# A change to a kernel

A Trainium2 kernel in raw Bass. Each change is traced through the code before it is run; then its result is given, and at the end why.

## The inputs

From the reference program:

~~~python
D_MODEL = 1024
BATCH = 1
SEQ = 256
DEPTH = 2
DEC_BATCH = 1
DEC_SEQ = 64
PAST_LEN = 512
CHUNK = 64
QBLOCK = 128
HEAD_DIM = 64
GROUP_WIDTH = D_MODEL // 4
N_GH = GROUP_WIDTH // HEAD_DIM
RMS_EPS = 1e-6
ROPE_THETA = 10000.0
LRU_WIDTH = GROUP_WIDTH
LRU_BLOCKS = N_GH
LRU_BLOCK = LRU_WIDTH // LRU_BLOCKS
CONV_W = 4
LRU_C = 8.0
MLA_HEADS = N_GH
MLA_Q_RANK = GROUP_WIDTH
MLA_KV_RANK = GROUP_WIDTH // 2
MLA_NOPE = HEAD_DIM
MLA_ROPE = HEAD_DIM // 2
MLA_V = HEAD_DIM
RET_HEADS = N_GH
RET_DK = HEAD_DIM
RET_DV = HEAD_DIM
MLSTM_HEADS = N_GH
MLSTM_DK = HEAD_DIM
MLSTM_DV = HEAD_DIM
FFN_HIDDEN = -(-8 * D_MODEL // (3 * 256)) * 256
IN_SIZES = (LRU_WIDTH, LRU_WIDTH,
            MLA_Q_RANK, MLA_KV_RANK, MLA_ROPE,
            RET_HEADS * RET_DK, RET_HEADS * RET_DK, RET_HEADS * RET_DV, RET_HEADS * RET_DV,
            MLSTM_HEADS * MLSTM_DK, MLSTM_HEADS * MLSTM_DK, MLSTM_HEADS * MLSTM_DV, MLSTM_HEADS * MLSTM_DV,
            2 * MLSTM_HEADS)
~~~

The reference program's inputs, by name, type and shape:

~~~text
x_prompt: float32 [1, 256, 1024]
x_sample: float32 [1, 64, 1024]
cache_mla_ckv: float32 [2, 1, 512, 128]
cache_mla_krope: float32 [2, 1, 512, 32]
state_lru_h: float32 [2, 1, 256]
state_lru_conv: float32 [2, 1, 3, 256]
state_ret: float32 [2, 1, 4, 64, 64]
state_mlstm_C: float32 [2, 1, 4, 64, 64]
state_mlstm_n: float32 [2, 1, 4, 64]
state_mlstm_m: float32 [2, 1, 4]
norm_mix: float32 [2, 1024]
w_in: float32 [2, 1024, 2984]
lru_conv_w: float32 [2, 4, 256]
lru_conv_b: float32 [2, 256]
lru_wa: float32 [2, 4, 64, 64]
lru_ba: float32 [2, 256]
lru_wx: float32 [2, 4, 64, 64]
lru_bx: float32 [2, 256]
lru_lambda: float32 [2, 256]
mla_q_norm: float32 [2, 256]
mla_wq_b: float32 [2, 256, 384]
mla_qn_norm: float32 [2, 64]
mla_qr_norm: float32 [2, 32]
mla_kv_norm: float32 [2, 128]
mla_kr_norm: float32 [2, 32]
mla_wkv_b: float32 [2, 128, 512]
mla_kn_norm: float32 [2, 64]
mlstm_b_if: float32 [2, 8]
out_norm: float32 [2, 1024]
w_out: float32 [2, 1024, 1024]
norm_ffn: float32 [2, 1024]
w_gu: float32 [2, 1024, 5632]
w_down: float32 [2, 2816, 1024]
~~~

## The kernel

This version passes the check below. Parts that the changes do not touch are left out, as marked.

~~~python
from contextlib import ExitStack
import numpy as np
import concourse.bass as bass
from concourse import mybir
ALU = mybir.AluOpType
ACT = mybir.ActivationFunctionType
AX = mybir.AxisListType
F32 = mybir.dt.float32
P = 128
D = 1024
KT = D // P
SEQ, DEC, PAST = 256, 64, 512
DEPTH = 2
T = SEQ + DEC
TP = 384
NT = TP // P
G = 256
H, HD = 4, 64
# ... lines 19 to 22 left out
FFN = 2816
FT = FFN // P
# ... lines 25 to 30 left out
KTILES = 7
# ... lines 32 to 36 left out
SIG_MIN = -43.0
# ... lines 38 to 41 left out
SLOT = KT * 256
# ... lines 43 to 49 stand in the diff
def constants():
    parts, at, n = [], {}, 0
# ... lines 52 to 55 left out
        at[name] = (n, a.shape[1])
# ... lines 57 to 85 left out
ROWS = {}
# ... lines 87 to 95 left out
def layer_uses():
    u = [("cpT", (2,)), ("ms1", (3,))]
    u += [(f"kv{i}", (i + 1,)) for i in range(3, KTILES)]
    dense = [0]
    def d(*names):
# ... lines 101 to 111 stand in the diff
        u += [(f"ds{h}", (2 + h % 2,)), (f"do{h}", (6 + h % 2,))]
    d("rq0", "rq1", "rk0", "rk1")
    fill = [("rv1",), ("rvt0", "lx0", "rvt1"), ("lx1",), ("rg0",)]
# ... lines 115 to 142 left out
def weight_chunks():
# ... lines 144 to 148 left out
    c += [(f"f{j}", "w_gu", P * j, P) for j in range(FT)]
    c += [(f"y{q}_{r}", "w_down", 256 * q, r) for q in range(4) for r in range(3)]
    return c
# ... lines 152 to 158 stand in the diff
LAST_USE.update({f"y{q}_2": f"yc{q}" for q in range(NQ)})
def build(nc, I, O):
    with ExitStack() as ctx:
        def sb(name, shape):
            return ctx.enter_context(nc.sbuf_tensor(name, shape, F32))
        sems = {}
        def sem(name):
            if name not in sems:
                sems[name] = ctx.enter_context(nc.semaphore(name))
            return sems[name]
        ring = sb("ring", [P, SLOTS, SLOT])
        cst = sb("cst", [P, NCONST])
        _, cat = constants()
        def C(name, rows=P):
            a, n = cat[name]
            return cst[0:rows, a:a + n]
        ident = C("ident")
        xT = sb("xT", [P, KT, T])
        hT = sb("hT", [P, KT, TP])
        mixT = sb("mixT", [P, KT, T])
# ... lines 179 to 184 left out
        lamt = sb("lamt", [P, 4, DEPTH * 2])
# ... lines 186 to 195 left out
        m0 = sb("m0", [H, DEPTH])
# ... lines 197 to 207 left out
        u34 = view(FT * T + 6 * T, T)
        p1c = view(FT * T + 7 * T, T).rearrange("p (j n) -> p j n", j=2)
        u2 = view(FT * T + 8 * T, HT)
# ... lines 211 to 247 left out
        WORK = 10770
        work = sb("work", [P, WORK])
        wk = 0
# ... lines 251 to 257 left out
        qh = part(H, T)
        kf = part(2, TP)
        raw = part(4, T)
        raws = [raw[:, n, :] for n in range(4)]
# ... lines 262 to 272 stand in the diff
        a3 = work[:, MSLOTS * 3 * 512:MSLOTS * 3 * 512 + (FT // 2) * 3 * HT].rearrange("p (k s n) -> p k s n", s=3, n=HT)
# ... lines 274 to 279 stand in the diff
        rows = gate[0:NROWS, 0, 0:P]
        cin = ytm[:, :, :, :].rearrange("p t h e -> p (t h e)")[:, 0:DEPTH * 256].rearrange("p (l k a d) -> p l k a d", l=DEPTH, k=2, a=2)
        yst = sb("yst", [P, 6, NT * H])
        sst = sb("sst", [HD + 1, 2, 2, HD])
        gif = raw[0:H, 0, :]
        gff = raw[0:H, 1, :]
        lfr = raw[0:H, 2, :]
        mift = sb("mift", [P, NT, 64])
        bro = raw[0:H, 3, :]
        mro = sb("mro", [H, T])
        r1 = sb("r1", [H, TP])
        r2 = sb("r2", [H, T])
        r3 = sb("r3", [H, DEC + H])
        nm = sb("nm", [H, TP])
# ... lines 294 to 296 left out
        ps = ctx.enter_context(nc.psum_tensor("ps", [P, 8, 512], F32))
# ... lines 298 to 301 left out
        banks = dict(uses)
# ... lines 303 to 308 left out
        before = {}
# ... lines 310 to 316 left out
        def wait_filled(eng, use, l):
            k = banks[use][0]
            eng.wait_ge(filled[k], l * nfill[k] + order[use])
        def claim(pe, use, l):
            for prev in before[use]:
                if prev is not None:
                    k = banks[prev][0]
                    pe.wait_ge(read[k], l * nfill[k] + order[prev])
                elif l > 0:
                    for k in {banks[last[b_]][0] for b_ in banks[use]}:
                        pe.wait_ge(read[k], l * nfill[k])
                else:
                    top = max(banks[use])
                    pe.wait_ge(sem("x_turned"), top + 1)
                    if 0 in banks[use]:
                        pe.wait_ge(sem("cols_ready"), 1)
        def bank(use, a, n, rows_=P):
            base = banks[use][0] * 512
            return flat[0:rows_, base + a:base + a + n]
        made = {}
        per = {}
        def need(eng, name, l, n, k=None):
            assert per.setdefault(name, n) == n, name
            eng.wait_ge(sem(name), l * n + (n if k is None else k))
        def stepper(eng, chain):
            def step(ins, name=None, bank_read=None):
                if bank_read is not None:
                    use, l = bank_read
                    k = banks[use][0]
                    ins.then_inc(read[k], 1)
                    eng.wait_ge(read[k], l * nfill[k] + order[use])
                    return
                k = name or chain
                made[k] = made.get(k, 0) + 1
                ins.then_inc(sem(k), 1)
                eng.wait_ge(sem(k), made[k])
            return step
        def now_read(eng, use):
            eng.sem_inc(read[banks[use][0]], 1)
# ... lines 356 to 361 left out
        def wait_used(eng, name, l):
            if name in LAST_USE:
                wait_filled(eng, LAST_USE[name], l)
            else:
                q, r = int(name[1]), int(name[3])
                eng.wait_ge(sem("y_used"), l * 2 * NQ + 2 * q + r + 1)
# ... lines 368 to 370 left out
        def row(name, n, src, at=0):
# ... lines 372 to 411 left out
        def _(sp):
            for e in range(2):
                half = slice(e * D // 2, (e + 1) * D // 2)
                sp.dma_start(xtm[:, 1, half], I["x_prompt"][0, P:2 * P, half]).then_inc(sem(f"x_loaded{e}"), 16)
                sp.dma_start(xtm[0:DEC, 2, half], I["x_sample"][0, :, half]).then_inc(sem(f"x_loaded{e}"), 16)
# ... lines 417 to 462 left out
            for n, (a, e) in enumerate(((0, 512), (512, 768), (896, 1024), (768, 896))):
# ... lines 464 to 466 left out
                if n < 2:
                    sp.wait_ge(sem("y_out_s"), n + 1)
                    sp.dma_start(O["ys"][0, :, a:e], yout[0:DEC, 2, a:e]).then_inc(sem("y_written"), 16)
# ... lines 470 to 475 left out
        def wait_chunk(eng, name, l):
            g = l * NCH + CHUNK_AT[name]
            eng.wait_ge(sem(f"loaded{g % SLOTS}"), 32 * (g // SLOTS + 1))
        MIX_CHUNKS = [f"f{j}" for j in range(1, FT)] + [f"y{q}_{r}" for q in range(NQ) for r in range(3)]
        def quarters(name, l):
            g = l * NCH + CHUNK_AT[name]
            n = 3 if name.endswith("_2") else 4
            return ring[:, g % SLOTS, 0:n * 512].rearrange("p (k j g n) -> p k j g n", j=2, g=2, n=P), n
# ... lines 484 to 489 stand in the diff
                s2, s3, s4 = (sums[:, i % MSLOTS, s, 0:n, :] for s in range(3))
                if i < MSLOTS:
                    wait_filled(pool, "co3", l)
# ... lines 493 to 499 stand in the diff
                step(tt(s3, a11, a21, ALU.subtract))
                step(tt(a21, a21, a22, ALU.add))
# ... lines 502 to 517 left out
            for l in range(DEPTH):
                if l == 0:
# ... lines 520 to 523 left out
                    wait_chunk(pool, "ql", 0)
# ... lines 525 to 531 left out
                        pool.dma_start(cdst, csrc, allow_slow_non_contiguous=True).then_inc(sem("consts_loaded"), 16)
# ... lines 533 to 544 stand in the diff
                    arrived = sem("tables_loaded") if h < 2 else sem("latents_loaded")
# ... lines 546 to 551 stand in the diff
                    step(nc.gpsimd.memset(x[both, 0:n], 0.0))
# ... lines 553 to 557 left out
                def rotate(n):
# ... lines 559 to 566 left out
                    if n < 2:
                        for a in range(2):
                            rs = slice(a * HD, (a + 1) * HD)
# ... lines 570 to 608 left out
                if l + 1 < DEPTH:
                    wait_filled(pool, f"yc{NQ - 1}", l)
# ... lines 611 to 615 left out
        def _(pe):
            mm = nc.tensor.matmul
            def fill(ins, use):
                ins.then_inc(filled[banks[use][0]], 1)
# ... lines 620 to 633 left out
            for n, k in enumerate((0, 2, 4, 5, 6, 7)):
                if n == 4:
                    pe.wait_ge(sem("gain_rows"), 16)
                    nc.tensor.transpose(ps[:, 0, 0:NGAIN], rows[0:NGAIN, :], ident[0:NGAIN, 0:NGAIN]).then_inc(
                        sem("rows_turned"), 1)
# ... lines 639 to 653 left out
            def feature(use, l, name, c, m, right=hT, ks=range(KT)):
                if ks[0] == 0:
                    claim(pe, use, l)
                    wait_chunk(pe, name, l)
                w = chunk(name, l, 256)
                for k in ks:
                    if right is not hT:
                        if l == 0 and k < KT // 2:
                            pe.wait_ge(sem("cols_ready"), k + 2)
                        else:
                            pe.wait_ge(sem("mix_gained"), l * KT // 2 + k + 1 - (0 if l else KT // 2))
# ... lines 665 to 674 stand in the diff
                    ins = nc.tensor.transpose(bank(u, t * P, P), wt[:, p, t * P:(t + 1) * P], ident)
                fill(ins, u)
# ... lines 677 to 689 left out
            def head_out(use, l, h, wready, e, state, cross, mlstm):
# ... lines 691 to 699 left out
                for s, tiles in enumerate(((0, 1), (2,))):
                    for t in tiles:
                        a, b_ = vw[:, h % 2, t, 0:e], ktm[:, t, h * HD:(h + 1) * HD]
                        if not mlstm:
                            a, b_ = b_, a
# ... lines 705 to 721 left out
            for l in range(DEPTH):
# ... lines 723 to 741 left out
                if l == 0:
                    pe.wait_ge(sem("rows_loaded"), 16 * len(ROWLOADS))
                    pe.wait_ge(sem("x_turned"), KT)
                    nc.tensor.transpose(ps[:, 7, 0:NROWS], rows[:, :], ident[0:NROWS, 0:NROWS]).then_inc(
                        sem("rows_turned"), 1)
# ... lines 747 to 752 left out
                wait_chunk(pe, "kvr", l)
                w = chunk("kvr", l, 168)
                for t in range(NT):
                    for k in range(KT):
# ... lines 757 to 764 stand in the diff
                    for ll in range(DEPTH):
                        for p in range(2):
# ... lines 767 to 779 stand in the diff
                    ins = nc.tensor.transpose(bank("cnT", t * P, P), ckvn[:, t, :], ident)
                fill(ins, "cnT")
                claim(pe, "qms", l)
                need(pe, "qlat", l, 2)
# ... lines 784 to 810 stand in the diff
                        ins = nc.tensor.transpose(bank("rT", (n * NT + t) * H, H), src[:, t * P:(t + 1) * P],
                                                  ident[0:H, 0:H])
# ... lines 813 to 815 left out
                for p in range(2):
                    ins = mm(bank("gx", H + p * DEC, DEC), C("pairrow", H)[:, p * P:(p + 1) * P], r3[:, 0:DEC],
                             start=True, stop=True)
# ... lines 819 to 825 stand in the diff
                    if "k" in what:
# ... lines 827 to 839 left out
                def value_part(p, ks):
# ... lines 841 to 845 left out
                    for k in ks:
                        ins = mm(bank(u, 0, T), w[:, k, p * P:(p + 1) * P], hT[:, k, 0:T], start=(k == 0), stop=(k == KT - 1),
                                 skip_group_check=True)
# ... lines 849 to 972 left out
                def product(use, l, i, p, right, opens, closes):
# ... lines 974 to 980 stand in the diff
                                7: sums[:, i % MSLOTS, 1, k, :]}[p]
                        ins = mm(bank(use, at * HT, HT), left, right(k), start=(opens and k == 0 and at == 0),
# ... lines 983 to 1007 left out
                def hidden_units(j):
                    wait_chunk(pe, f"f{j}", l)
                    fa, fb, fc = f"fa{j}", f"fb{j}", f"fc{j}"
                    def raw_h(jj, t):
                        def right(k):
                            if j == 1:
                                need(pe, "h_ready", l, 4, k + 1)
                            return hT[:, 2 * k + jj, t * HT:(t + 1) * HT]
                        return right
# ... lines 1017 to 1023 stand in the diff
# ... lines 1024 to 1048 left out
                for q in range(NQ):
# ... lines 1050 to 1056 left out
                    for r in range(3):
                        i = FT - 1 + 3 * q + r
                        wait_chunk(pe, f"y{q}_{r}", l)
                        opens, closes = r == 0, r == 2
                        def raw_a(jj, t, r=r, q=q):
                            def right(k):
                                if q == 0:
                                    need(pe, "hidden", l, FT // 2, 4 * r + k + 1)
                                return aT[:, 2 * (4 * r + k) + jj, t * HT:(t + 1) * HT]
# ... lines 1066 to 1112 left out
        def _(act):
# ... lines 1114 to 1143 left out
            def mix_gains(l, tiles):
                for k in tiles:
                    A(xgm[:, k, :], xT[:, k, :], ACT.Copy, scale=col("norm_mix", l * KT + k)).then_inc(sem("mix_gained"), 1)
# ... lines 1147 to 1153 left out
            for l in range(DEPTH):
# ... lines 1155 to 1163 left out
                def key_stats(tiles, n0):
                    for n, i in enumerate(tiles):
                        u = f"kv{i}"
                        wait_filled(act, u, l)
                        kv = bank(u, 0, 512).rearrange("p (h e) -> p h e", h=H)
                        step(A(vb[:, i, :, :], kv[:, :, HD:], ACT.Copy), "vb_ready")
                        if n0 + n > 0:
                            need(act, "k_ms", l, KTILES, n0 + n)
                        step(A(ksq[:, :, :], kv[:, :, 0:HD], ACT.Square), "k_squared")
# ... lines 1173 to 1184 left out
                if l == 0:
                    key_stats(PAST_TILES, 0)
                need(act, "kvr_gif_args", l, 2, 1)
                step(A(small[:, 0:NT], small[:, 8:8 + NT], ACT.Ln, scale=1.0 / KVR, bias=eps_c[:, :]))
                step(A(small[:, 3:3 + NT], small[:, 11:11 + NT], ACT.Ln, scale=1.0 / ROPE, bias=eps_c[:, :]))
                step(A(small[:, 0:6], small[:, 0:6], ACT.Exp, scale=-0.5), "kvr_gif_done")
                if l == 0:
                    act.wait_ge(sem("cols_ready"), KT // 2 + 2)
# ... lines 1193 to 1201 stand in the diff
                    now_read(act, u)
                def value_copy(which, grp, p):
                    u = f"{which}t{p}"
                    wait_filled(act, u, l)
# ... lines 1206 to 1233 stand in the diff
                wait_filled(act, "rT", l)
                step(A(ctm[:, :, :].rearrange("p t h -> p (t h)"), bank("rT", 0, 12), ACT.Copy))
# ... lines 1236 to 1327 left out
                if l == 0:
                    act.wait_ge(sem("lam"), 2)
# ... lines 1330 to 1382 left out
            act.dma_start(O["ys"][0, :, 768:1024], yout[0:DEC, 2, 768:1024]).then_inc(sem("y_written"), 16)
        @block.vector
        def _(dve):
# ... lines 1386 to 1440 left out
            def lam_tables():
                lam = cols[:, ROWS["lam"]:ROWS["lam"] + DEPTH * 2]
                step(v.scalar_tensor_tensor(out=lamt[:, 0, :], in0=lam, scalar=-1.0, in1=lam, op0=ALU.mult, op1=ALU.max), "lam")
                step(v.memset(gq[:, :], SCALE))
                step(v.scalar_tensor_tensor(out=gq[0:HD, :], in0=cols[0:HD, ROWS["qn"]:ROWS["qn"] + DEPTH], scalar=SCALE,
                                            in1=cols[0:HD, ROWS["kn"]:ROWS["kn"] + DEPTH], op0=ALU.mult, op1=ALU.mult))
                dve.wait_ge(sem("lam_exp"), 1)
                z, s, s2, acc = (lamt[:, i, :] for i in (1, 0, 2, 3))
                step(v.tensor_scalar(s2, z, 2.0, None, ALU.add))
                step(v.reciprocal(acc, s2))
                step(v.tensor_tensor(s, z, acc, ALU.mult))
                step(v.tensor_tensor(s2, s, s, ALU.mult))
                step(v.memset(acc, 1.0 / 15))
                for n in (13, 11, 9, 7, 5, 3, 1):
                    step(v.tensor_tensor(acc, acc, s2, ALU.mult))
                    step(v.tensor_scalar(acc, acc, 1.0 / n, None, ALU.add))
                step(v.tensor_tensor(acc, acc, s, ALU.mult))
                step(v.tensor_scalar(s2, lam, -1.0, 0.0, ALU.mult, ALU.max))
                step(v.scalar_tensor_tensor(out=acc, in0=acc, scalar=2.0, in1=s2, op0=ALU.mult, op1=ALU.add))
                step(v.tensor_scalar(c8[:, :], acc, -LRU_C, None, ALU.mult))
                step(v.tensor_scalar(c16[:, :], acc, -2 * LRU_C, None, ALU.mult), "lam")
            def state_tables():
                dve.wait_ge(sem("rows_turned"), 3)
                step(v.tensor_copy(ct[:, :, :, 0:HD], ps[:, 3, :].rearrange("p (l h d) -> p l h d", l=DEPTH, h=H)), "ct_ready")
            for l in range(DEPTH):
                if l == 0:
                    dve.wait_ge(sem("pre_filled"), KT)
                    dve.wait_ge(sem("rows_turned"), 1)
# ... lines 1469 to 1473 left out
                def key_copies(tiles, n0):
                    for n, i in enumerate(tiles):
                        need(dve, "k_squared", l, KTILES, n0 + n + 1)
                        step(v.tensor_copy(kb[:, i, :, 0:HD],
                                           bank(f"kv{i}", 0, 512).rearrange("p (h e) -> p h e", h=H)[:, :, 0:HD]),
                             bank_read=(f"kv{i}", l))
                        step(v.tensor_reduce(small[:, 72 + 4 * i:76 + 4 * i], ksq[:, :, :], AX.X, ALU.add), "k_ms")
                def query_latents(p):
                    wait_filled(dve, f"ql{p}", l)
                    step(v.tensor_tensor(qls[:, p, 0:T], bank(f"ql{p}", 0, T), rstd[:, :], ALU.mult), "qlat_raw")
# ... lines 1484 to 1489 stand in the diff
                    need(dve, "qlat_sq", l, 2)
                    step(v.tensor_tensor(qls[:, 0, 0:T], qls[:, 0, 0:T], qls[:, 1, 0:T], ALU.add), "qlat")
                if l == 0:
                    dve.wait_ge(sem("rows_turned"), 2)
                    step(v.tensor_copy(cols[:, NGAIN:], ps[:, 7, NGAIN:NROWS]), "cols_ready")
# ... lines 1495 to 1503 stand in the diff
                wait_filled(dve, "kvr", l)
                kvr = bank("kvr", 0, 504).rearrange("p (t n) -> p t n", t=NT)
                step(v.tensor_copy(mift[:, :, :].rearrange("p t (g n) -> p t g n", g=2)[:, :, :, 0:H],
# ... lines 1507 to 1513 stand in the diff
                step(v.tensor_reduce(small[:, 11:14], sc[:, :, KVR:KVR + ROPE], AX.X, ALU.add), "kvr_gif_args")
# ... lines 1515 to 1517 left out
                step(v.tensor_tensor(ckvn[:, :, :], ckvn[:, :, :],
# ... lines 1519 to 1528 stand in the diff
                step(v.tensor_scalar(gff[:, :], ps[32:32 + H, f_at, 0:T], cols[32:32 + H, ROWS["b_f"] + l:ROWS["b_f"] + l + 1],
                                     None, ALU.add), bank_read=("mgt", l))
# ... lines 1531 to 1539 left out
                step(v.tensor_tensor(hi(rt), lo(krn[:, :, :]), sn, ALU.mult))
# ... lines 1541 to 1580 stand in the diff
                step(v.tensor_tensor(q12[:, :, HD:], q12[:, :, HD:],
                                     small[:, 32:44].unsqueeze(2).broadcast_to([P, 12, ROPE]), ALU.mult))
# ... lines 1583 to 1587 left out
                step(v.tensor_tensor(hi(tmp), lo(x), sn, ALU.mult))
# ... lines 1589 to 1599 stand in the diff
                                         ALU.mult), "qg_d" if p else None)
# ... lines 1601 to 1820 left out
                h_at = lambda j, t: hT[:, j::2, t * HT:(t + 1) * HT]
                step(v.tensor_tensor(h3[:, 0], h_at(0, 1), h_at(0, 0), ALU.subtract), "h_sums")
                step(v.tensor_tensor(h_at(0, 1), h_at(1, 1), h_at(0, 1), ALU.subtract), "h_sums")
                step(v.tensor_tensor(h3[:, 1], h_at(1, 1), h3[:, 0], ALU.subtract), "h_sums")
                step(v.tensor_tensor(h3[:, 2], h_at(1, 0), h3[:, 1], ALU.subtract), "h_sums")
                def first_gate_up():
# ... lines 1827 to 1831 left out
                    step(v.tensor_tensor(c[:, T:2 * T], bank("fb0", 0, T), rstd[:, :], ALU.mult), bank_read=("fb0", l))
                def gate_up(j):
# ... lines 1834 to 1840 stand in the diff
                    step(v.tensor_tensor(u34.rearrange("p (t n) -> p t n", t=2),
# ... lines 1842 to 1847 left out
                def gated(j):
# ... lines 1849 to 1851 left out
                    if j % 2 == 1:
                        k = j // 2
                        a11, a12, a21, a22 = (aT[:, 2 * k + jj, t * HT:(t + 1) * HT] for jj in range(2) for t in range(2))
# ... lines 1855 to 1866 left out
                for q in range(NQ):
                    ya, yb, yc = f"ya{q}", f"yb{q}", f"yc{q}"
# ... lines 1869 to 1875 stand in the diff
                    if tail:
                        now_read(dve, ya)
# ... lines 1878 to 1920 left out
    arrays, ins, outs = {}, {}, {}
# ... lines 1922 to 1924 left out
        ins[name] = nc.dram_tensor(f"in_{name}", a.shape, _mybir.dt.from_np(a.dtype), kind="ExternalInput").ap()
# ... lines 1926 to 1933 left out
~~~

## The check

Each version is built for the chip and then run in the instruction-level simulator with its race detector on. The run must end, and the outputs must be finite and agree with the reference within bounds. A version can fail by a data race, a semaphore race, a deadlock, NaN or inf, wrong values, a read of memory that it has not written, or a refusal by the build. The simulator fills memory that was never written with NaN and refuses most reads of bytes that still belong to an earlier tile.

## Change 1, to the kernel above

~~~diff
--- before.py
+++ after.py
@@ -43,7 +43,11 @@
 SLOTS = 5
 HT = T // 2
 NQ = KT // 2
+PAIRS = ("mo", "mv", "mq", "mk")
+NPAIR = len(PAIRS)
 MIXES = FT - 1 + 3 * NQ
+MADE = NPAIR + MIXES
+P1S = NPAIR + FT - 1 + NQ
 MSLOTS = 3
 SCORE_PARTS = ((0, 384), (448, 64))
 WARM = 12
@@ -101,11 +105,11 @@
         for n in names:
             u.append((n, (dense[0] % 2,)))
             dense[0] += 1
-    d("ql0", "ql1", "kvr", "mo0", "mo1", "mgt", "mv0", "mv1")
-    u += [("cnT", (4,)), ("qms", (5,))]
-    d("mvt0", "mvt1")
-    u += [("qt0", (6,)), ("qt1", (7,)), ("qt2", (2,))]
-    d("mq0", "mq1", "mk0", "mk1")
+    d("ql0", "ql1", "kvr")
+    u += [("moa", (2,)), ("mob", (6,)), ("moc", (1,)), ("mgt", (0,)), ("mva", (5,)), ("mvb", (7,)), ("mvc", (4,))]
+    u += [("cnT", (6,)), ("qms", (0,)), ("qt0", (1,)), ("qt1", (2,)), ("qt2", (6,)), ("mvt0", (5,)), ("mvt1", (7,))]
+    u += [("mqa", (4,)), ("mqb", (0,)), ("mqc", (3,)), ("mka", (1,)), ("mkb", (2,)), ("mkc", (7,))]
+    dense[0] = 0
     u += [(f"kv{i}", (4 + i,)) for i in range(3)]
     u += [("rT", (3,)), ("gx", (2,)), ("mkt", (6, 7))]
     for h in range(H):
@@ -152,7 +156,7 @@
 CHUNKS = weight_chunks()
 CHUNK_AT = {c[0]: i for i, c in enumerate(CHUNKS)}
 NCH = len(CHUNKS)
-LAST_USE = {"kvr": "kvr", "ql": "ql1", "mo": "mo1", "mv": "mv1", "mq": "mq1", "mk": "mk1", "rq": "rq1",
+LAST_USE = {"kvr": "kvr", "ql": "ql1", "mo": "moc", "mv": "mvc", "mq": "mqc", "mk": "mkc", "rq": "rq1",
             "rk": "rk1", "rg": "rg1", "rv": "rv1", "lx": "lx1", "lg": "lg1"}
 LAST_USE.update({f"o{i}": f"o{2 * i + 1}" for i in range(4)})
 LAST_USE.update({f"f{j}": f"fc{j}" if j else "fb0" for j in range(FT)})
@@ -262,11 +266,14 @@
         ktm = part(NT, G)
         vaug = part(NT, H, HD + 1)
         gate = part(2, T)
+        dmx_at = wk
         dmx = part(512)
         dh = part(2, 512)
+        wt_at = wk
         wt = part(2, 576)
         vw = part(2, NT, HD + 1)
         qg = part(H, P)
+        ytm_at = wk
         ytm = part(NT, H, HD)
         ybm = part(NT, H, HD)
         sums = work[:, 0:MSLOTS * 3 * 512].rearrange("p (m s k n) -> p m s k n", m=MSLOTS, s=3, k=4)
@@ -274,6 +281,14 @@
         xg = work[:, MSLOTS * 3 * 512:MSLOTS * 3 * 512 + KT * T].rearrange("p (k n) -> p k n", k=KT)
         h3 = mixT[:, :, :].rearrange("p k n -> p (k n)")[:, 0:3 * 4 * HT].rearrange("p (s k n) -> p s k n", s=3, k=4)
         xgm = mixT
+        hp = mixT[:, :, :].rearrange("p k n -> p (k n)").rearrange("p (s k n) -> p s k n", s=4, k=4)
+        pair_sums = [x.rearrange("p (s k n) -> p s k n", s=3, k=4) for x in
+                     (work[:, dmx_at:dmx_at + 1536], work[:, ytm_at:ytm_at + 1536])]
+        pair_t = sb("pair_t", [P, 4 * HT])
+        pair_p1, pair_u2, pair_u34 = pair_t[:, 0:HT], pair_t[:, HT:T], pair_t[:, T:2 * T]
+        pair_out = {"mo": gate[:, :, :].rearrange("p k n -> p (k n)"), "mq": raw[:, 0:2, :].rearrange("p k n -> p (k n)"),
+                    "mk": raw[:, 2:4, :].rearrange("p k n -> p (k n)")}
+        wt_pair = work[:, wt_at:wt_at + 1152]
         dhf = dh[:, :, :].rearrange("p a n -> p (a n)")
         ysq = dhf[:, 0:NT * G].rearrange("p (t h e) -> p t h e", t=NT, h=H)
         pastT = ybm[:, :, :, :].rearrange("p t h e -> p (t h e)")[:, 256:768]
@@ -484,6 +499,23 @@
         @block.gpsimd
         def _(pool):
             step = stepper(pool, "pool_chain")
+            def pair_weights(l, i):
+                name = PAIRS[i]
+                w, _ = quarters(name, l)
+                s2, s3, s4 = (pair_sums[i % 2][:, s] for s in range(3))
+                if i < 2:
+                    wait_filled(pool, ("ql1", "kvr")[i], l)
+                    if l == 0 and i == 1:
+                        pool.wait_ge(sem("rows_turned"), 3)
+                else:
+                    wait_used(pool, PAIRS[i - 2], l)
+                wait_chunk(pool, name, l)
+                a11, a12, a21, a22 = w[:, :, 0, 0, :], w[:, :, 1, 0, :], w[:, :, 0, 1, :], w[:, :, 1, 1, :]
+                tt = nc.gpsimd.tensor_tensor
+                step(tt(s3, a11, a21, ALU.subtract))
+                step(tt(a21, a21, a22, ALU.add))
+                step(tt(s2, a21, a11, ALU.subtract))
+                step(tt(s4, a12, s2, ALU.subtract), "mixed")
             def mix_weights(l, i):
                 name = MIX_CHUNKS[i]
                 w, n = quarters(name, l)
@@ -493,7 +525,7 @@
                 else:
                     wait_used(pool, MIX_CHUNKS[i - MSLOTS], l)
                 if i == 1:
-                    need(pool, "h_sums", l, 4)
+                    need(pool, "h_sums", l, 8)
                 wait_chunk(pool, name, l)
                 a11, a12, a21, a22 = w[:, :, 0, 0, :], w[:, :, 1, 0, :], w[:, :, 0, 1, :], w[:, :, 1, 1, :]
                 tt = nc.gpsimd.tensor_tensor
@@ -533,12 +565,15 @@
                     for cdst, csrc in SMALL[5::2]:
                         pool.dma_start(cdst, csrc, allow_slow_non_contiguous=True).then_inc(sem("tables_loaded"), 16)
                     pool.dma_start(cst[:, c1:], I["consts"][:, c1:]).then_inc(sem("tables_loaded"), 16)
+                for i in range(2):
+                    pair_weights(l, i)
                 need(pool, "ckv_new", l, 1)
                 out(O["p_ckv"][l, 0].rearrange("(t p) c -> p t c", p=P), ckvn[:, 0:2, :])
                 out(O["s_ckv"][l, 0], ckvn[0:DEC, 2, :])
                 need(pool, "krope_new", l, 1)
                 out(O["p_krope"][l, 0].rearrange("(t p) c -> p t c", p=P), krr[:, 0:2, :])
                 out(O["s_krope"][l, 0], krr[0:DEC, 2, :])
+                pair_weights(l, 2)
                 need(pool, "m_rows", l, 1)
                 pool.wait_ge(sem("tables_loaded"), NTABLES + 32 * l)
                 for h in range(H):
@@ -546,6 +581,7 @@
                     pool.dma_start(r2b[h], r2[h:h + 1, :].unsqueeze(1).broadcast_to([1, P, T])).then_inc(arrived, 16)
                 out(O["p_mm"][l].rearrange("b h -> h b"), mro[:, SEQ - 1:SEQ])
                 out(O["s_mm"][l].rearrange("b h -> h b"), mro[:, T - 1:T])
+                pair_weights(l, 3)
                 need(pool, "q_ready", l, 1)
                 both, first = slice(QD, QD + 2), slice(QD, QD + 1)
                 for x, n, masked, val in ((kT, KTILES * P, 64, NEG), (qT, TP, 0, 1.0)):
@@ -665,10 +701,41 @@
                     ins = mm(bank(use, 0, T, m), w[:, k, c:c + m], right[:, k, 0:T], start=(k == 0), stop=(k == KT - 1))
                 if ks[-1] == KT - 1:
                     fill(ins, use)
+            def feature_pair(name, l):
+                i = PAIRS.index(name)
+                w, _ = quarters(name, l)
+                s2, s3, s4 = (pair_sums[i % 2][:, s] for s in range(3))
+                a, b_, c = f"{name}a", f"{name}b", f"{name}c"
+                def one(use, at, left, right, opens=False):
+                    for k in range(KT // 2):
+                        ins = mm(bank(use, at * HT, HT), left(k), right(k), start=(opens and k == 0),
+                                 stop=(k == KT // 2 - 1), skip_group_check=True)
+                    return ins
+                def half(jj, t):
+                    return lambda k: hT[:, 2 * k + jj, t * HT:(t + 1) * HT]
+                def half_sum(n):
+                    if i == 0:
+                        need(pe, "h_sums", l, 8, n)
+                    return lambda k: hp[:, n - 1, k, :]
+                wait_chunk(pe, name, l)
+                claim(pe, a, l)
+                one(a, 0, lambda k: w[:, k, 0, 0, :], half(0, 0), True)
+                one(a, 2, lambda k: w[:, k, 1, 0, :], half(1, 0))
+                claim(pe, c, l)
+                one(c, 1, lambda k: w[:, k, 1, 1, :], half_sum(4), True)
+                claim(pe, b_, l)
+                need(pe, "mixed", l, MADE, i + 1)
+                one(b_, 0, lambda k: w[:, k, 0, 1, :], half_sum(1), True)
+                fill(one(b_, 1, lambda k: s3[:, k, :], half_sum(2)), b_)
+                fill(one(a, 1, lambda k: s2[:, k, :], half_sum(3)), a)
+                fill(one(c, 0, lambda k: s4[:, k, :], half(1, 1)), c)
             def value_tiles(which, l, p):
                 u = f"{which}t{p}"
                 claim(pe, u, l)
-                need(pe, "v_raw", l, 4, (0 if which == "mv" else 2) + p + 1)
+                if which == "mv":
+                    need(pe, "pair_made", l, NPAIR, 2)
+                else:
+                    need(pe, "v_raw", l, 2, p + 1)
                 if which == "rv":
                     need(pe, "wt_pad", l, 1)
                 for t in range(NT):
@@ -757,8 +824,6 @@
                         ins = mm(bank("kvr", t * 168, 168), hT[:, k, t * P:(t + 1) * P], w[:, k, :],
                                  start=(k == 0), stop=(k == KT - 1))
                 fill(ins, "kvr")
-                for p in range(2):
-                    feature(f"mo{p}", l, "mo", p * P, P)
                 if l == 0:
                     pe.wait_ge(sem("cin_loaded"), 16 * len(CIN))
                     wait_bank_read(pe, "ms1", l)
@@ -767,13 +832,13 @@
                             ins = nc.tensor.transpose(ps[:, 3, (2 * ll + p) * P:(2 * ll + p + 1) * P],
                                                       cin[:, ll, p].rearrange("q a d -> q (a d)"), ident)
                     ins.then_inc(sem("rows_turned"), 1)
+                feature_pair("mo", l)
                 claim(pe, "mgt", l)
                 need(pe, "mif_copied", l, 1)
                 for t in range(NT):
                     ins = nc.tensor.transpose(bank("mgt", t * P, P, 32 + H), mift[:, t, 0:32 + H], ident)
                 fill(ins, "mgt")
-                for p in range(2):
-                    feature(f"mv{p}", l, "mv", p * P, P)
+                feature_pair("mv", l)
                 claim(pe, "cnT", l)
                 need(pe, "ckv_new", l, 1)
                 for t in range(NT):
@@ -784,27 +849,24 @@
                 for t in range(NT):
                     ins = mm(bank("qms", t, 1), qls[:, 0, t * P:(t + 1) * P], C("ones")[:, 0:1], start=True, stop=True)
                 fill(ins, "qms")
-                for p in range(2):
-                    value_tiles("mv", l, p)
                 for t in range(NT):
                     claim(pe, f"qt{t}", l)
                     for p in range(2):
                         ins = mm(bank(f"qt{t}", 0, H * QD), qlT[:, p, t * P:(t + 1) * P], wqb[:, p, :],
                                  start=(p == 0), stop=(p == 1))
                     fill(ins, f"qt{t}")
+                for p in range(2):
+                    value_tiles("mv", l, p)
                 if l == 0:
                     pe.wait_ge(sem("small_loaded"), 16 * len(SMALL[4::2]))
                     pe.wait_ge(sem("tables_loaded"), NTABLES)
                     pe.wait_ge(sem("consts_loaded"), 16 * 5)
-                for p in range(2):
-                    feature(f"mq{p}", l, "mq", p * P, P)
-                for p in range(2):
-                    feature(f"mk{p}", l, "mk", p * P, P)
+                    pe.wait_ge(sem("ct_ready"), 1)
+                feature_pair("mq", l)
+                feature_pair("mk", l)
                 need(pe, "ckvT", l, 1)
                 latents_out(range(3))
                 claim(pe, "rT", l)
-                if l == 0:
-                    pe.wait_ge(sem("ct_ready"), 1)
                 need(pe, "m_rows", l, 1)
                 for n, src in enumerate((r1, nm)):
                     for t in range(NT):
@@ -819,7 +881,7 @@
                 fill(ins, "gx")
                 feature("rq0", l, "rq", 0, P)
                 key_tiles("mkt", l, "mk_ready", 2)
-                need(pe, "mq_ready", l, 2)
+                need(pe, "mq_ready", l, 4)
                 def d_scores(h):
                     causal_scores(f"ds{h}", l, h)
                 def turn_keys(h, what="kq"):
@@ -974,7 +1036,7 @@
                     w, n = quarters(MIX_CHUNKS[i], l)
                     at = {1: 0, 2: 2, 6: 1, 5: 0, 7: 1, 3: 0, 4: 1}[p]
                     if p in (3, 5, 6, 7):
-                        need(pe, "mixed", l, MIXES, i + 1)
+                        need(pe, "mixed", l, MADE, NPAIR + i + 1)
                     for k in range(n):
                         left = {1: w[:, k, 0, 0, :], 2: w[:, k, 1, 0, :], 3: sums[:, i % MSLOTS, 2, k, :],
                                 4: w[:, k, 1, 1, :], 5: w[:, k, 0, 1, :], 6: sums[:, i % MSLOTS, 0, k, :],
@@ -1017,7 +1079,7 @@
                     def h_sum(n, made_n):
                         def right(k):
                             if j == 1 and k == 0:
-                                need(pe, "h_sums", l, 4, made_n)
+                                need(pe, "h_sums", l, 8, 4 + made_n)
                             return hT[:, 2 * k, HT:T] if n is None else h3[:, n, k, :]
                         return right
                     claim(pe, fa, l)
@@ -1193,9 +1255,12 @@
                 need(act, "kvr_gif_args", l, 2, 2)
                 step(A(lfr[:, :], lfr[:, :], ACT.Exp, scale=-1.0))
                 step(A(lfr[:, :], lfr[:, :], ACT.Ln, bias=one_c[0:H, :]), "kvr_gif_done")
-                if l == 0:
-                    act.wait_ge(sem("lam"), 1)
-                    A(lamt[:, 1, :], lamt[:, 0, :], ACT.Exp, scale=-1.0).then_inc(sem("lam_exp"), 1)
+                def pair_first(name):
+                    i = PAIRS.index(name)
+                    if i > 0:
+                        need(act, "pair_made", l, NPAIR, i)
+                    wait_filled(act, f"{name}a", l)
+                    step(A(pair_p1, bank(f"{name}a", 0, HT), ACT.Copy), "p1_copied")
                 def value_raw(u, p):
                     wait_filled(act, u, l)
                     step(A(wt[:, p, 0:T], bank(u, 0, T), ACT.Copy), "v_raw")
@@ -1206,28 +1271,35 @@
                     step(A(vaug[:, :, 2 * p:2 * p + 2, 0:HD],
                            bank(u, 0, NT * P).rearrange("p (t h e) -> p t h e", t=NT, h=2), ACT.Copy), f"vaug_{grp}")
                     now_read(act, u)
-                for p in range(2):
-                    value_raw(f"mv{p}", p)
+                pair_first("mo")
+                pair_first("mv")
                 wait_filled(act, "cnT", l)
                 step(A(ckvT[:, 0:3 * P], bank("cnT", 0, 3 * P), ACT.Copy), "ckvT")
                 now_read(act, "cnT")
                 wait_filled(act, "qms", l)
                 rsqrt_(l, small[:, 16:16 + NT], bank("qms", 0, NT), QR, name="qlat_rstd", use="qms")
-                for p in range(2):
-                    value_copy("mv", "d", p)
                 need(act, "q_copied", l, 1)
                 step(A(qsq[:, :, :, :].rearrange("p t h e -> p (t h e)"),
                        qtm[:, :, :, :].rearrange("p t h e -> p (t h e)"), ACT.Square), "q_stats")
+                for p in range(2):
+                    value_copy("mv", "d", p)
                 need(act, "q_ms", l, 1)
                 step(A(small[:, 20:32], small[:, 44:56], ACT.Ln, scale=1.0 / HD, bias=eps_c[:, :]))
                 step(A(small[:, 32:44], small[:, 56:68], ACT.Ln, scale=1.0 / ROPE, bias=eps_c[:, :]))
                 step(A(small[:, 20:44], small[:, 20:44], ACT.Exp, scale=-0.5), "q_stats")
+                pair_first("mq")
+                need(act, "pair_made", l, NPAIR, 3)
+                for n in range(4):
+                    rs = slice(n % 2 * HD, n % 2 * HD + HD)
+                    step(A(qh[rs, n, :], raw[rs, n // 2, :], ACT.Copy), "mq_ready")
+                pair_first("mk")
+                if l == 0:
+                    act.wait_ge(sem("lam"), 1)
+                    A(lamt[:, 1, :], lamt[:, 0, :], ACT.Exp, scale=-1.0).then_inc(sem("lam_exp"), 1)
+                key_stats(range(3), KTILES - 3)
+                need(act, "pair_made", l, NPAIR, 4)
                 for p in range(2):
-                    wait_filled(act, f"mk{p}", l)
-                    step(A(kf[:, p, 0:T], bank(f"mk{p}", 0, T), ACT.Copy, scale=0.125), "mk_ready")
-                    now_read(act, f"mk{p}")
-                key_stats(range(3), KTILES - 3)
-                need(act, "gate_arg", l, 2)
+                    step(A(kf[:, p, 0:T], raw[:, 2 + p, :], ACT.Copy, scale=0.125), "mk_ready")
                 sigmoid(gate[:, :, :].rearrange("p t n -> p (t n)"), one_c[:, :], "gate_d")
                 need(act, "k_ms", l, KTILES)
                 rsqrt_(l, small[:, 100:128], small[:, 72:100], HD, name="k_rstd")
@@ -1484,6 +1556,47 @@
                     step(v.scalar_tensor_tensor(out=qlT[:, p, 0:T], in0=bank(f"ql{p}", 0, T), scalar=col("q_norm", 2 * l + p),
                                                 in1=rstd[:, :], op0=ALU.mult, op1=ALU.mult))
                     now_read(dve, f"ql{p}")
+                def half_sums():
+                    h_at = lambda j, t: hT[:, j::2, t * HT:(t + 1) * HT]
+                    step(v.tensor_tensor(hp[:, 0], h_at(0, 1), h_at(0, 0), ALU.subtract), "h_sums")
+                    step(v.tensor_tensor(hp[:, 1], h_at(1, 1), h_at(0, 1), ALU.subtract), "h_sums")
+                    step(v.tensor_tensor(hp[:, 2], h_at(1, 1), hp[:, 0], ALU.subtract), "h_sums")
+                    step(v.tensor_tensor(hp[:, 3], h_at(1, 0), hp[:, 2], ALU.subtract), "h_sums")
+                def pair_result(name):
+                    a, b_, c = (f"{name}{x}" for x in "abc")
+                    p1, u2, u34 = pair_p1, pair_u2, pair_u34
+                    if name == "mv":
+                        c11, c22 = wt_pair[:, 0:HT], wt_pair[:, 576 + HT:576 + T]
+                        mid = wt_pair[:, HT:HT + 832].rearrange("p (k n) -> p k n", k=2)[:, :, 0:HT]
+                    else:
+                        out = pair_out[name]
+                        c11, c22 = out[:, 0:HT], out[:, 3 * HT:4 * HT]
+                        mid = out[:, HT:3 * HT].rearrange("p (k n) -> p k n", k=2)
+                    halves = lambda x: x.rearrange("p (k n) -> p k n", k=2)
+                    need(dve, "p1_copied", l, P1S, PAIRS.index(name) + 1)
+                    step(v.tensor_tensor(u2, p1, bank(a, HT, HT), ALU.add))
+                    step(v.tensor_tensor(c11, p1, bank(a, 2 * HT, HT), ALU.add), bank_read=(a, l))
+                    wait_filled(dve, b_, l)
+                    step(v.tensor_tensor(halves(u34), halves(bank(b_, 0, T)), u2.unsqueeze(1).broadcast_to([P, 2, HT]), ALU.add))
+                    step(v.tensor_tensor(c22, u34[:, HT:T], bank(b_, 0, HT), ALU.add), bank_read=(b_, l))
+                    wait_filled(dve, c, l)
+                    if name == "mo":
+                        step(v.tensor_tensor(mid, halves(u34), halves(bank(c, 0, T)), ALU.add), bank_read=(c, l))
+                        step(v.tensor_scalar(pair_out[name], pair_out[name], SIG_MIN, None, ALU.max), "pair_made")
+                    else:
+                        step(v.tensor_tensor(mid, halves(u34), halves(bank(c, 0, T)), ALU.add), "pair_made")
+                        now_read(dve, c)
+                def scans():
+                    one = C("ones", H)[:, 0:1]
+                    for a, e, init in ((0, SEQ, 0.0), (SEQ, T, m0[:, l:l + 1])):
+                        step(v.tensor_tensor_scan(bro[:, a:e], C("ones", H)[:, 0:1].broadcast_to([H, e - a]), lfr[:, a:e],
+                                                  0.0, ALU.mult, ALU.add))
+                        step(v.tensor_tensor_scan(mro[:, a:e], lfr[:, a:e], gif[:, a:e], init, ALU.add, ALU.max))
+                    step(v.tensor_tensor(r1[:, 0:T], gif[:, :], bro[:, :], ALU.subtract))
+                    step(v.tensor_tensor(r2[:, :], bro[:, :], mro[:, :], ALU.subtract))
+                    step(v.tensor_scalar(r3[:, 0:DEC], r2[:, SEQ:T], m0[:, l:l + 1], None, ALU.add))
+                    step(v.tensor_scalar(r3[:, DEC:DEC + H], ident[0:H, 0:H], r3[:, DEC - 1:DEC], None, ALU.mult))
+                    step(v.tensor_scalar(nm[:, 0:T], mro[:, :], -1.0, None, ALU.mult), "m_rows")
                 def latent_sum():
                     step(v.memset(qlT[:, :, T:TP], 0.0), "qlat")
                     step(v.memset(qls[:, 0, T:TP], 0.0))
@@ -1495,9 +1608,9 @@
                 query_latents(0)
                 if l > 0:
                     key_copies(PAST_TILES[0:2], 0)
-                if l > 0:
                     key_copies(PAST_TILES[2:], 2)
                 query_latents(1)
+                half_sums()
                 if l == 0:
                     key_copies(PAST_TILES, 0)
                 latent_sum()
@@ -1507,7 +1620,7 @@
                                    kvr[:, :, 160:168].rearrange("p t (g n) -> p t g n", g=2)), "mif_copied")
                 step(v.tensor_copy(ckvn[:, :, :], kvr[:, :, 0:KVR]))
                 step(v.tensor_copy(krn[:, :, :], kvr[:, :, KVR:160]), bank_read=("kvr", l))
-                sc = ysq[:, :, :, :].rearrange("p t h e -> p t (h e)")
+                sc = ktm
                 step(v.tensor_tensor(sc[:, :, 0:KVR], ckvn[:, :, :], ckvn[:, :, :], ALU.mult))
                 step(v.tensor_tensor(sc[:, :, KVR:KVR + ROPE], krn[:, :, :], krn[:, :, :], ALU.mult))
                 step(v.tensor_reduce(small[:, 8:11], sc[:, :, 0:KVR], AX.X, ALU.add))
@@ -1519,10 +1632,9 @@
                                      small[:, 0:3].unsqueeze(2).broadcast_to([P, NT, KVR]), ALU.mult))
                 step(v.tensor_tensor(ckvn[:, :, :], ckvn[:, :, :],
                                      bcn[:, l, 0:KVR].unsqueeze(1).broadcast_to([P, NT, KVR]), ALU.mult), "ckv_new")
-                for p in range(2):
-                    wait_filled(dve, f"mo{p}", l)
-                    step(v.tensor_scalar(gate[:, p, :], bank(f"mo{p}", 0, T), SIG_MIN, None, ALU.max), "gate_arg")
-                    now_read(dve, f"mo{p}")
+                if l == 0:
+                    state_tables()
+                pair_result("mo")
                 wait_filled(dve, "mgt", l)
                 step(v.tensor_scalar(gif[:, :], bank("mgt", 0, T, H), col("b_i", l, H), None, ALU.add))
                 f_at = banks["mgt"][0]
@@ -1541,40 +1653,22 @@
                 step(v.tensor_tensor(krr[:, :, :], krn[:, :, :], c2, ALU.mult))
                 step(v.tensor_tensor(lo(krr[:, :, :]), lo(krr[:, :, :]), lo(rt), ALU.subtract))
                 step(v.tensor_tensor(hi(krr[:, :, :]), hi(krr[:, :, :]), hi(rt), ALU.add), "krope_new")
-                if l == 0:
-                    state_tables()
-                    lam_tables()
                 need(dve, "kvr_gif_done", l, 2, 2)
                 step(v.scalar_tensor_tensor(out=lfr[:, :], in0=gff[:, :], scalar=0.0, in1=lfr[:, :],
                                             op0=ALU.min, op1=ALU.subtract))
+                scans()
+                pair_result("mv")
                 need(dve, "qlat_rstd", l, 1)
                 for t in range(NT):
                     wait_filled(dve, f"qt{t}", l)
                     step(v.tensor_scalar(qtm[:, t, :, :].rearrange("p h e -> p (h e)"), bank(f"qt{t}", 0, H * QD),
                                          small[:, 16 + t:17 + t], None, ALU.mult), bank_read=(f"qt{t}", l))
                 now_made(dve, "q_copied")
-                one = C("ones", H)[:, 0:1]
-                for a, e, init in ((0, SEQ, 0.0), (SEQ, T, m0[:, l:l + 1])):
-                    step(v.tensor_tensor_scan(bro[:, a:e], C("ones", H)[:, 0:1].broadcast_to([H, e - a]), lfr[:, a:e],
-                                              0.0, ALU.mult, ALU.add))
-                    step(v.tensor_tensor_scan(mro[:, a:e], lfr[:, a:e], gif[:, a:e], init, ALU.add, ALU.max))
-                step(v.tensor_tensor(r1[:, 0:T], gif[:, :], bro[:, :], ALU.subtract))
-                step(v.tensor_tensor(r2[:, :], bro[:, :], mro[:, :], ALU.subtract))
-                step(v.tensor_scalar(r3[:, 0:DEC], r2[:, SEQ:T], m0[:, l:l + 1], None, ALU.add))
-                step(v.tensor_scalar(r3[:, DEC:DEC + H], ident[0:H, 0:H], r3[:, DEC - 1:DEC], None, ALU.mult))
-                step(v.tensor_scalar(nm[:, 0:T], mro[:, :], -1.0, None, ALU.mult), "m_rows")
                 need(dve, "q_stats", l, 2, 1)
                 q12 = qtm[:, :, :, :].rearrange("p t h e -> p (t h) e")
                 s12 = qsq[:, :, :, :].rearrange("p t h e -> p (t h) e")
                 step(v.tensor_reduce(small[:, 44:56], s12[:, :, 0:HD], AX.X, ALU.add))
                 step(v.tensor_reduce(small[:, 56:68], s12[:, :, HD:], AX.X, ALU.add), "q_ms")
-                for p in range(2):
-                    wait_filled(dve, f"mq{p}", l)
-                    for a in range(2):
-                        rs = slice(a * HD, (a + 1) * HD)
-                        ins = v.tensor_copy(qh[rs, 2 * p + a, :], ps[rs, banks[f"mq{p}"][0], 0:T])
-                        step(ins, "mq_ready" if a else None)
-                    now_read(dve, f"mq{p}")
                 need(dve, "q_stats", l, 2, 2)
                 step(v.tensor_tensor(q12[:, :, 0:HD], q12[:, :, 0:HD],
                                      small[:, 20:32].unsqueeze(2).broadcast_to([P, 12, HD]), ALU.mult))
@@ -1589,11 +1683,16 @@
                 step(v.tensor_tensor(x, x, c2, ALU.mult))
                 step(v.tensor_tensor(lo(x), lo(x), lo(tmp), ALU.subtract))
                 step(v.tensor_tensor(hi(x), hi(x), hi(tmp), ALU.add), "q_ready")
+                pair_result("mq")
+                if l == 0:
+                    lam_tables()
+                pair_result("mk")
                 key_copies(range(3), KTILES - 3)
                 if l == 0:
                     dve.wait_ge(sem("small_loaded"), 16 * len(SMALL[4::2]))
                     dve.wait_ge(sem("tables_loaded"), NTABLES)
                 need(dve, "glb", l, 1)
+                need(dve, "mq_ready", l, 4)
                 for p in range(2):
                     step(v.tensor_tensor(qg[:, 2 * p:2 * p + 2, 0:DEC], qh[:, 2 * p:2 * p + 2, SEQ:T],
                                          glb[:, H + p * DEC:H + (p + 1) * DEC].unsqueeze(1).broadcast_to([P, 2, DEC]),
@@ -1834,7 +1933,7 @@
                     fa, fb, fc = f"fa{j}", f"fb{j}", f"fc{j}"
                     c = cb[:, j % 2, :]
                     p1 = p1c[:, j % 2, :]
-                    need(dve, "p1_copied", l, FT - 1 + NQ, j)
+                    need(dve, "p1_copied", l, P1S, NPAIR + j)
                     step(v.tensor_tensor(u2, p1, bank(fa, HT, HT), ALU.add))
                     step(v.tensor_tensor(c[:, 0:HT], p1, bank(fa, 2 * HT, HT), ALU.add), bank_read=(fa, l))
                     wait_filled(dve, fb, l)
@@ -1869,7 +1968,7 @@
                     p1 = p1c[:, q % 2, :]
                     x11, x22 = xT[:, 2 * q, 0:HT], xT[:, 2 * q + 1, HT:T]
                     mid = xT[:, 2 * q:2 * q + 2, :].rearrange("p k n -> p (k n)")[:, HT:3 * HT]
-                    need(dve, "p1_copied", l, FT - 1 + NQ, FT + q)
+                    need(dve, "p1_copied", l, P1S, NPAIR + FT + q)
                     step(v.tensor_tensor(u2, p1, bank(ya, HT, HT), ALU.add))
                     tail = l == DEPTH - 1 and q == NQ - 1
                     step(v.tensor_tensor(x11, x11, p1, ALU.add))
~~~

### Trace

1. The hunks, in order.
 - Constants: `PAIRS`, `NPAIR` 4, `MADE`, `P1S`.
 - `layer_uses`: mo, mv, mq and mk take three banks each (a, b, c); mgt moves to bank 0, cnT to 6, qms to 0, qt to 1, 2, 6, mvt to 5, 7; `dense[0]` is reset.
 - `LAST_USE`: the four chunks end at `moc`, `mvc`, `mqc`, `mkc`.
 - Work: offsets for dmx, wt and ytm; views `hp` on mixT, `pair_sums` on dmx+dh and ytm+ybm; a new `pair_t` of 640 columns; `pair_out` in gate and raw; `wt_pair`.
 - Pool: `pair_weights`; `h_sums` becomes 8 per layer; calls for pairs 0 to 3.
 - PE: `feature_pair` replaces `feature`; the cin transposes come before mo; `ct_ready` is waited before mq; `mq_ready` is 4, `mixed` counts to `MADE`.
 - ACT: `pair_first`; the value, mq and mk copies; `lam_exp` later.
 - DVE: `half_sums`, `pair_result`, `scans`; `sc` becomes ktm; order changes; p1 counts use `P1S`.

2. Constants. FT = 22 and NQ = 4, so MIXES = 21 + 12 = 33, MADE = 37 and P1S = 4 + 21 + 4 = 29. Per layer Pool makes 4 + 33 `mixed`; `need(pe, "mixed", l, MADE, NPAIR + i + 1)` runs from 5 to 37. `p1_copied` has 4 from pairs, then `NPAIR + j` for j = 1..21, then `NPAIR + FT + q` = 26..29. Both agree.

3. Is the algebra right? With A11 = `w[:, k, 0, 0]`, A12 = `w[:, k, 1, 0]`, A21 = `w[:, k, 0, 1]`, A22 = `w[:, k, 1, 1]`, Pool makes S3 = A11−A21, S1 = A21+A22 in place, S2 = S1−A11, S4 = A12−S2. `hp` holds T1, T3, T2 and B21−T2, the negative of T4. Bank a gets P1 at 0, P2 at 320, P6 at 160; b gets P5, P7; c gets P3 at 0, −P4 at 160. Then `u2` = P1+P6, `c11` = P1+P2, `u34` = [U4, U3], `c22` = U3+P5, `mid` = [C12, C21]. For mv the mid pieces fall at wt columns 160 and 576, c22 at 736, which is row 1 columns 160 to 320. Correct.

4. Do the flags survive? In bank a `opens` is set on the first matmul only; P2 and P6 start with no `first_mm`. The Trainium skill's PSUM page says such a matmul overwrites where the bit is clear, and the columns are disjoint within 480 of 512. Banks b and c do likewise. Only one matmul group per bank carries the clear, so this closes.

5. Do the bank sequences match the fills? Bank 0: ql0, kvr, mgt, qms, mqb, then rq0 (the fourteen old dense uses also ended on even). Bank 1: ql1, moc, qt0, mka. Bank 2: cpT, moa, qt1, mkb, gx. Bank 6: kv5, mob, cnT, qt2, kv2. PE fills in that order. Bank 3 takes ms1, mqc, rT; `ct_ready` now precedes mqc, after `state_tables()` reads `ps[:, 3, :]`. Closes.

6. Do the new views overwrite live bytes? cin lies in ytm; `pair_weights(0, 1)` waits `rows_turned` 3, which the cin transposes raise. dmx 512 plus dh 1024 ends exactly at wt. ysq was in dh, and `sc = ktm` moves that scratch off it. `hp` covers mixT, also `xgm`; `half_sums()` follows `query_latents(1)`, which waits for ql1, though the producer of hT is in left-out lines. mq goes to raw 0 and 1, mk to raw 2 and 3, where gif, gff, lfr and bro lived; `scans()` ran earlier on DVE with each step waited. No printed line contradicts these.

7. Operand rules: every new VectorE instruction reads at most one PSUM input, as in `halves(bank(b_, 0, T))` plus `u2.unsqueeze(1)`. Pool reads only SBUF: ring and work. Legal.

8. Now the waits between ACT and DVE for mo. DVE in program order: reduce into `small[:, 11:14]` with `"kvr_gif_args"`, the ckvn products, `"ckv_new"`, `state_tables()` when l is 0, `pair_result("mo")`, then `wait_filled(dve, "mgt", l)`, `gif`, `gff`. Inside `pair_result("mo")` the first wait is `need(dve, "p1_copied", l, P1S, PAIRS.index(name) + 1)`, at l = 0 a wait for 1.

9. Who gives `p1_copied` its 1? Only `pair_first("mo")` on ACT: `step(A(pair_p1, bank(f"{name}a", 0, HT), ACT.Copy), "p1_copied")`. ACT in program order: `need(act, "kvr_gif_args", l, 2, 1)`, the Ln and Exp of `small` with `"kvr_gif_done"`, (cols_ready and hidden mix work), `need(act, "kvr_gif_args", l, 2, 2)`, Exp and Ln of `lfr`, and only then, after the defs, `pair_first("mo")`. So ACT must see `kvr_gif_args` at 2 before it can copy P1.

10. Who gives `kvr_gif_args` its 2? The reduce in step 8 gives 1. Is the second perhaps ahead of `pair_result("mo")`? Its line is left out. What ACT does after the wait is `A(lfr, lfr, ACT.Exp, scale=-1.0)` and `Ln` with bias one; DVE later forms min(gff, 0) minus lfr. That is the log of a sigmoid, so lfr must hold the magnitude of gff when ACT starts. gff is written by `step(v.tensor_scalar(gff[:, :], ps[32:32 + H, f_at, 0:T], ...), bank_read=("mgt", l))`, which stands after `pair_result("mo")`. The increment that announces lfr therefore follows from gff and must come later in DVE's stream.

11. Could another engine produce it? The count is of DVE's argument for ACT, and gff's only printed writer is that DVE line. Any engine deriving lfr from gff still has to wait for it. The mgt transposes on PE may proceed, since `mif_copied` precedes; that does not help, because DVE does not reach them.

12. Hand values at l = 0: `kvr_gif_args` = 1, `p1_copied` = 0, `mixed` up to 2, moa, mob and moc filled. DVE stands at p1_copied ≥ 1; ACT stands at kvr_gif_args ≥ 2. The old code had no such edge: mo's clamp on DVE read PSUM after `wait_filled(dve, f"mo{p}", l)`, with no ACT instruction involved. Each engine runs its own queue in order, so neither wait can be passed.

13. Remaining places. Pool then stops at `need(pool, "krope_new", l, 1)`, and PE stops in or after mv, whose mvt tiles need `pair_made` 2. `pair_first("mv")` wants `pair_made` 1, sensibly. `mq_ready` 4 matches four ACT copies; DVE waits it before qg. `v_raw` 2 matches the two rv copies. `pair_p1` is rewritten only after the prior `pair_made`. Apart from step 12 no fault appears.

14. Weighing: the algebra, counts, banks and views hold on the printed lines. The cycle of steps 8 to 12 is met in the first layer on every schedule: DVE waits for ACT's copy of P1 while ACT waits for the gate argument that DVE makes after that. Its one hidden link is the placement of the second `kvr_gif_args`, fixed by the dependence of lfr on gff. The forecast is a run that stops in layer 0 with all engines waiting.

Verdict before the run: it deadlocks (chance of passing: 4 in 100).

### Result

The version deadlocked.

~~~text
DeadlockException: Deadlock detected!
simulate(): machine quiescent with 9 timeline(s) still parked — deadlock:
  Core 0: DVE waits for ACT, ACT waits for DVE.
  Core 0: DVE is stuck at I-7366 (TensorTensor, kernel.py:1577): p1_copied (Sem217) is 0 and must be >= 1. ACT I-5994 (Activation, kernel.py:1263) would add 1, but comes 3 instructions after I-5989, where ACT is stuck; 57 more instructions would add to it.
  Core 0: ACT is stuck at I-5989 (Activation, kernel.py:1256): kvr_gif_args (Sem214) is 1 and must be >= 2. DVE I-7385 (TensorScalarPtr, kernel.py:1643) would add 1, but comes 11 instructions after I-7366, where DVE is stuck; 2 more instructions would add to it.
  Core 0: PL is stuck at I-450 (DMACopy, kernel.py:541): krope_new (Sem142) is 0 and must be >= 1. DVE I-7399 (TensorTensor, kernel.py:1655) would add 1, but comes 18 instructions after I-7366, where DVE is stuck; 1 more instruction would add to it.
  Core 0: PE is stuck at I-1728 (EventSemaphore, just before kernel.py:845): read6 (Sem114) is 1 and must be >= 2. ACT I-6003 (EventSemaphore, just before kernel.py:1189) would add 1, but comes 8 instructions after I-5989, where ACT is stuck; 32 more instructions would add to it.
  Core 0: SP is stuck at I-100 (DMACopy, kernel.py:475): filled3 (Sem103) is 1 and must be >= 2. PE I-1792 (Matmult, kernel.py:711) would add 1, b
~~~

## Trying a fix

Steps 8 to 12 found this cycle: DVE at line 1577 needs `p1_copied` 1, which ACT gives at 1263, behind its wait at 1256 for `kvr_gif_args` 2, given by DVE at 1643. `pair_result("mo")` must follow that increment; moving it leaves ACT's order alone.

~~~diff
--- before.py
+++ after.py
@@ -1635,5 +1635,4 @@
                 if l == 0:
                     state_tables()
-                pair_result("mo")
                 wait_filled(dve, "mgt", l)
                 step(v.tensor_scalar(gif[:, :], bank("mgt", 0, T, H), col("b_i", l, H), None, ALU.add))
@@ -1654,4 +1653,5 @@
                 step(v.tensor_tensor(lo(krr[:, :, :]), lo(krr[:, :, :]), lo(rt), ALU.subtract))
                 step(v.tensor_tensor(hi(krr[:, :, :]), hi(krr[:, :, :]), hi(rt), ALU.add), "krope_new")
+                pair_result("mo")
                 need(dve, "kvr_gif_done", l, 2, 2)
                 step(v.scalar_tensor_tensor(out=lfr[:, :], in0=gff[:, :], scalar=0.0, in1=lfr[:, :],
~~~

DVE now makes gff, the second `kvr_gif_args` and `krope_new` before it needs P1. PE reaches the mgt fill without any read of the mo banks, and ACT can copy P1 after its lfr work. No count or space changes, and mv, mq and mk keep their order. The remaining risk is a race that the stop hid, most likely over mixT or the borrowed work columns, whose other users are partly left out. Chance of passing: 70 in 100.

The patched version passed the check.

The pass confirms that the order broke the run and that `pair_result("mo")` can wait until after `krope_new`; the patched version was not run on a chip. It cures the fault: both hunks are one move. It gives up reading mo early, so cnT's claim of bank 6 now also stands behind DVE's work up to `krope_new`. Putting `pair_first("mo")` ahead of ACT's second `kvr_gif_args` wait should also break the cycle, so the try's "must follow that increment" holds only while ACT's order stays as it is.

## Why change 1 failed

The deciding rule, from the Trainium skill's PSUM page, is that the ScalarE and VectorE queues are strict FIFO; its debugging page lists unsatisfiable semaphore waits as a cause of hangs. Before the change, DVE clamped mo straight from PSUM after PE's fill, so nothing between `ckv_new` and `gff` waited for ACT's later copies. A chip would hang too (not run).

The trace in hindsight. The forecast was right, and steps 8 to 12 decided it. Step 9 has one false phrase, "hidden mix work": no ACT mix work lies there, since the printed `cols_ready` wait stands directly before `need(act, "kvr_gif_args", l, 2, 2)`.

Step 10 inferred the place of a left-out line from the sigmoid data; the message settles it, with I-7385 coming 11 instructions after I-7366. Step 13's `v_raw` count also rests on left-out rv calls. The message narrows its account of PE: PE is past mv but stops before the mvt tiles, at the claim of cnT's bank 6, because DVE has not read mob.

Step 2's total of 29 per layer fits the message: 1 + 57 = 58 over two layers. Step 6's overlaps and step 5's bank orders were not reached in full by the failing run; they passed in the simulator in the patched version.

To carry over. When work is split so that one engine first copies a partial result for another, list both engines' in-order waits around the new handshake and follow each to its producer, through any third engine. A producer may stand behind a wait on the other engine, but not behind one that can be met only by work after the wait that needs this producer, as `pair_first("mo")` stood behind the `gff`-dependent `kvr_gif_args`.
